# A change to a kernel

A Trainium2 kernel in Tile for eight cores. Each change is traced through the code before it is run; then its result is given, and at the end why.

## The inputs

From the reference program:

~~~python
D_MODEL = 2048
BATCH = 1
SEQ = 512
DEPTH = 1
N_MIXERS = 3
HEAD_DIM = 64
N_HEADS = D_MODEL // HEAD_DIM
N_KV = N_HEADS // 8
GQA_GROUP = N_HEADS // N_KV
Q_DIM = N_HEADS * HEAD_DIM
KV_DIM = N_KV * HEAD_DIM
ATTN_SCALE = HEAD_DIM ** -0.5
BLOCK = 128
SWA_WINDOW = 128
DIL_PATTERNS = ((128, 1), (512, 4), (2048, 16))
N_DIL = len(DIL_PATTERNS)
IDX_HEADS = 16
IDX_DIM = 64
TOPK_MAX = 256
D_FF = 256 * math.ceil(8 * D_MODEL / (3 * 256))
DEEPNORM_ALPHA = (2 * DEPTH) ** 0.25
DEEPNORM_BETA = (8 * DEPTH) ** -0.25
LN_EPS = 1e-5
A_IN = Q_DIM + 2 * KV_DIM
B_IN = N_DIL * (Q_DIM + 2 * KV_DIM)
C_SPLITS = (Q_DIM, Q_DIM + KV_DIM, Q_DIM + 2 * KV_DIM,
            Q_DIM + 2 * KV_DIM + IDX_HEADS * IDX_DIM,
            Q_DIM + 2 * KV_DIM + IDX_HEADS * IDX_DIM + IDX_DIM)
C_IN = C_SPLITS[-1] + IDX_HEADS
kernel_name = 'hybrid_swa_dilated_dsa_deepnorm'
_drawn_inputs = setup_float32
def setup_float32(seed: int = 0) -> dict:
    key = jax.random.key(0)
    ks = jax.random.split(key, 12)
    n_a, n_b, n_c = (_n_layers_of(m) for m in range(N_MIXERS))
    def nrm(k, shape, scale):
        return jax.random.normal(k, shape, jnp.float32) * scale
    out_scale = Q_DIM ** -0.5 * DEEPNORM_BETA
    return {
        'x': nrm(ks[0], (BATCH, SEQ, D_MODEL), 1.0),
        'a_w_in': nrm(ks[1], (n_a, D_MODEL, A_IN), D_MODEL ** -0.5),
        'a_sinks': nrm(ks[2], (n_a, N_HEADS), 0.5),
        'a_w_out': nrm(ks[3], (n_a, Q_DIM, D_MODEL), out_scale),
        'b_w_in': nrm(ks[4], (n_b, D_MODEL, B_IN), D_MODEL ** -0.5),
        'b_w_out': nrm(ks[5], (n_b, Q_DIM, D_MODEL), out_scale),
        'c_w_in': nrm(ks[6], (n_c, D_MODEL, C_IN), D_MODEL ** -0.5),
        'c_w_out': nrm(ks[7], (n_c, Q_DIM, D_MODEL), out_scale),
        'ln_g': 1.0 + nrm(ks[8], (DEPTH, 2, D_MODEL), 0.02),
        'ln_b': nrm(ks[9], (DEPTH, 2, D_MODEL), 0.02),
        'ffn_w_gate_up': nrm(ks[10], (DEPTH, D_MODEL, 2 * D_FF), D_MODEL ** -0.5),
        'ffn_w_down': nrm(ks[11], (DEPTH, D_FF, D_MODEL), D_FF ** -0.5 * DEEPNORM_BETA),
    }
def setup_float32(seed=0):
    import zlib
    import numpy as np
    out = dict(_drawn_inputs(seed))
    spreads = {}
    factors = {'a_sinks': 3.987}
    for name, (base, spread) in spreads.items():
        noise = np.random.default_rng([zlib.crc32(name.encode()), seed]).standard_normal(out[name].shape)
        drawn = base * np.exp(spread * noise) if base else spread * noise
        out[name] = __import__('jax').numpy.asarray(drawn.astype(out[name].dtype))
    for name, factor in factors.items():
        out[name] = (out[name] * factor).astype(out[name].dtype)
    return out
def setup_inputs():
    return {k: jnp.asarray(v).astype(jnp.bfloat16) for k, v in setup_float32(0).items()}
~~~

## The kernel

This version passes the check below.

~~~python
import numpy as np
import concourse.bass as bass
from concourse import mybir
BF = mybir.dt.bfloat16
F32 = mybir.dt.float32
A = mybir.AluOpType
F = mybir.ActivationFunctionType
AX = mybir.AxisListType
ALPHA = float(2.0 ** 0.25)
EPS = 1e-5
D = 2048
KC = 16
NQ = 4
ALL = [list(range(8))]
def input_shard_spec():
    eight = ("core_a", "core_b", "hbm")
    return {
        "a_sinks": (None, eight),
        "a_w_out": (None, None, eight),
        "ffn_w_down": (None, None, eight),
    }
def kernel(tc, ins, outs):
    with tc.manual_schedule():
        _body(tc, ins, outs)
def _body(tc, ins, outs):
    nc = tc.nc
    x, w_in, sinks = ins["x"], ins["a_w_in"], ins["a_sinks"]
    w_out, w_gu, w_dn = ins["a_w_out"], ins["ffn_w_gate_up"], ins["ffn_w_down"]
    ln_g, ln_b = ins["ln_g"], ins["ln_b"]
    out = outs[0]
    slopes_np = (2.0 ** (-8.0 * np.arange(1, 33) / 32)).astype(np.float32).reshape(8, 4)
    slopes_d = nc.inline_tensor(slopes_np, name="alibi_slopes")
    def bs(q):
        return slice(q * 128, (q + 1) * 128)
    def kp(ap):
        return ap.rearrange("(k p) c -> p k c", p=128)
    def after(inst, dep):
        tc.add_manual_dep(inst.ins, dep.ins.name, mybir.DependencyInfo(mybir.DependencyClass.Sync, mybir.DependencyReason.DATA), reason="load order")
    with (
        tc.sbuf_pool(name="w", bufs=1) as wp,
        tc.sbuf_pool(name="c", bufs=1) as cp,
        tc.sbuf_pool(name="t", bufs=2) as tp,
        tc.sbuf_pool(name="cc", bufs=1) as ccp,
        tc.psum_pool(name="ps", bufs=1) as pp,
    ):
        def ps(shape, dt, tag):
            return pp.tile(shape, dt, name="ps_" + tag, tag=tag, bufs={"tr": 2, "sc": 2, "mm": 3, "st": 1}[tag])
        oT = [ccp.tile([128, 8, 2, 128], BF, name=f"oT{q}") for q in range(NQ)]
        zT = ccp.tile([128, NQ, KC, 130], BF, name="zT")
        st = ccp.tile([128, NQ, 8, 2], F32, name="st")
        hTa = ccp.tile([128, 40, 512], BF, name="hTa")
        hT = [hTa[:, 8 * j:8 * j + 8, :] for j in range(5)]
        xT = hTa[:, 0:16, :]
        hTt = ccp.tile([128, 8, 256], BF, name="hTt")
        st2 = ccp.tile([128, NQ, 8, 6], F32, name="st2")
        wkv = hTa[:, 36:40, :].rearrange("p a (s c) -> p (a s) c", s=4).rearrange("p (s k) c -> p s k c", k=2)
        yall = [oT[t][:].rearrange("p r c f -> p r (c f)") for t in range(NQ)]
        shared = [t[:] for t in oT] + [zT[:], st[:], hTa[:], hTt[:], st2[:]]
        with tc.collective(replica_groups=ALL, shared_outs=shared, sems=30) as cc:
            sems = list(cc.sems)
            def send(dst, src, pat, kind="repeat"):
                s = sems.pop(0)
                inc = cc.remote_dma_broadcast_einops(dst, src, remote_sem=s, **{kind: pat})
                cc.wait_inc(s, inc, acquire=[dst])
            def ld(o, i, eng=None):
                return (eng or nc.sync).dma_start(out=o, in_=i)
            front_cm = tc.sbuf_pool(name="front", bufs=1)
            fp = front_cm.__enter__()
            wq = fp.tile([128, KC, 256], BF, name="wq")
            wo = fp.tile([128, KC, 256], BF, name="wo")
            wg = wp.tile([128, KC, 640], BF, name="wg")
            wu = wp.tile([128, KC, 640], BF, name="wu")
            wt = wp.tile([128, KC, 256], BF, name="wt")
            wuf = wu[:].rearrange("p k c -> p (k c)")
            kvr = wuf[:, 0:1024].rearrange("p (k c) -> p k c", k=2)
            kvd = wuf[:, 1024:3072].rearrange("p (s k c) -> p s k c", s=8, k=2)
            xs = [wt[:, 8 * q:8 * q + 8, :].rearrange("p a f -> p (a f)") for q in range(2)]
            xs += [hTa[:, 16 + 4 * q:20 + 4 * q, :].rearrange("p a f -> p (a f)") for q in range(2)]
            ld(xs[0], x[0, 0:128, :])
            sp = nc.sync.partition_id()
            ld(kvr, w_in[0, bass.ds(sp * 256, 256), 2048:2560].rearrange("(k p) c -> p k c", p=128))
            for i in range(4):
                ld(wq[:, 4 * i:4 * i + 4, :], kp(w_in[0, 512 * i:512 * i + 512, bass.ds(sp * 256, 256)]))
            for q in range(1, NQ):
                ld(xs[q], x[0, q * 128:(q + 1) * 128, :])
            for i in range(2):
                ld(wo[:, 8 * i:8 * i + 8, :], kp(w_out[0, 1024 * i:1024 * i + 1024, :]))
            ap_ = nc.scalar.partition_id()
            slope = cp.tile([128, 4], F32, name="slope")
            ld(slope[:], slopes_d[bass.ds(ap_, 1), :].rearrange("a h -> (a h)").partition_broadcast(128), nc.scalar)
            sk_b = cp.tile([128, 4], BF, name="sk_b")
            ld(sk_b[:], sinks[0, :].partition_broadcast(128), nc.scalar)
            gbr = cp.tile([36, 128], BF, name="gbr")
            ld(gbr[0:16, :], ln_g[0, 0, :].rearrange("(k p) -> k p", p=128), nc.scalar)
            ld(gbr[16:32, :], ln_b[0, 0, :].rearrange("(k p) -> k p", p=128), nc.scalar)
            ld(gbr[32:34, :], ln_g[0, 0, bass.ds(ap_ * 256, 256)].rearrange("(k p) -> k p", p=128), nc.scalar)
            ld(gbr[34:36, :], ln_b[0, 0, bass.ds(ap_ * 256, 256)].rearrange("(k p) -> k p", p=128), nc.scalar)
            warm = cp.tile([128, 512], BF, name="warm")
            nc.vector.memset(warm[:], 0.0)
            ident_b = cp.tile([128, 128], BF, name="ident_b")
            nc.vector.memset(ident_b[:], 0.0)
            nc.gpsimd.affine_select(out=ident_b[:], in_=ident_b[:], compare_op=A.not_equal, fill=1.0, base=0, pattern=[[-1, 128]], channel_multiplier=1)
            ones_b = cp.tile([128, 128], BF, name="ones_b")
            nc.vector.memset(ones_b[:], 1.0)
            mhalf = cp.tile([128, 2], F32, name="mhalf")
            nc.vector.memset(mhalf[:], -0.5)
            for kk in range(2):
                for part in range(2):
                    o = kvd[:, :, kk, part * 64:part * 64 + 64].rearrange("p (g b) c -> p g b c", b=2)
                    i = kvr[:, kk, part * 256:part * 256 + 256].rearrange("p (g c) -> p g c", g=4).unsqueeze(2).to_broadcast([128, 4, 2, 64])
                    nc.vector.tensor_copy(o, i)
            send(wkv, kvd, "R p S k c -> S p R k c", kind="rearrange")
            dm = cp.tile([128, 256], F32, name="dm")
            nc.gpsimd.iota(dm[:], pattern=[[-1, 256]], base=128, channel_multiplier=1, allow_small_or_imprecise_dtypes=True)
            nc.gpsimd.affine_select(out=dm[:], in_=dm[:], compare_op=A.is_ge, fill=1e30, base=128, pattern=[[-1, 256]], channel_multiplier=1)
            nc.gpsimd.affine_select(out=dm[:], in_=dm[:], compare_op=A.is_ge, fill=1e30, base=-1, pattern=[[1, 256]], channel_multiplier=-1)
            bias = cp.tile([128, 4, 256], F32, name="bias")
            sink = cp.tile([128, 4], F32, name="sink")
            qT = cp.tile([128, 2, 512], BF, name="qT")
            kT = cp.tile([128, 512], BF, name="kT")
            v = cp.tile([128, NQ, 64], BF, name="v")
            def transposes(q):
                for hf in range(2):
                    p = ps([128, 8, 128], BF, "tr")
                    for k in range(8):
                        kk = hf * 8 + k
                        nc.tensor.transpose(p[:, k, :], xs[q][:, kk * 128:(kk + 1) * 128], ident_b[:])
                    if hf == 0:
                        nc.vector.tensor_copy(xT[:, 0:8, bs(q)], p[:])
                    else:
                        nc.scalar.copy(xT[:, 8:16, bs(q)], p[:])
            wkk = hTa[:, 28:32, :].rearrange("p a (s c) -> p (a s) c", s=4)
            def qproj(q):
                p = ps([128, 2, 128], F32, "mm")
                for c in range(2):
                    for k in range(KC):
                        nc.tensor.matmul(p[:, c, :], lhsT=wq[:, k, c * 128:(c + 1) * 128], rhs=xT[:, k, bs(q)], start=(k == 0), stop=(k == KC - 1))
                nc.scalar.activation(out=qT[:, :, bs(q)], in_=p[:], func=F.Copy, scale=-0.125)
            def kvproj(q):
                p = ps([128, 192], F32, "mm")
                for k in range(KC):
                    nc.tensor.matmul(p[:, 0:128], lhsT=wkk[:, k, :], rhs=xT[:, k, bs(q)], start=(k == 0), stop=(k == KC - 1))
                for k in range(KC):
                    nc.tensor.matmul(p[:, 128:192], lhsT=xT[:, k, bs(q)], rhs=wkv[:, k // 2, k % 2, 64:128], start=(k == 0), stop=(k == KC - 1))
                nc.vector.tensor_copy(kT[:, bs(q)], p[:, 0:128])
                nc.vector.tensor_copy(v[:, q, :], p[:, 128:192])
            att = {}
            def scores(n):
                k0 = 0 if n else 1
                W = (2 - k0) * 128
                ks = slice((n - 1 + k0) * 128, (n + 1) * 128)
                s_sb = tp.tile([128, 4, 256], F32, name="s_sb")
                nm = tp.tile([128, 4], F32, name="nm")
                den = tp.tile([128, 4], F32, name="den")
                pb = tp.tile([128, 4, 256], BF, name="pb")
                for h in range(4):
                    j = h % 2
                    if j == 0:
                        sp2 = ps([128, 2, 256], F32, "sc")
                    sp_ = sp2[:, j, :]
                    nc.tensor.matmul(sp_[:, 0:W], lhsT=qT[64 * j:64 * j + 64, h // 2, bs(n)], rhs=kT[64 * j:64 * j + 64, ks], start=True, stop=True)
                    nc.vector.tensor_tensor_reduce(out=s_sb[:, h, 0:W], in0=sp_[:, 0:W], in1=bias[:, h, k0 * 128:256], scale=1.0,
                                                   scalar=sink[:, h:h + 1], op0=A.add, op1=A.min, accum_out=nm[:, h:h + 1])
                    nc.scalar.activation(out=pb[:, h, 0:W], in_=s_sb[:, h, 0:W], func=F.Exp, scale=-1.0, bias=nm[:, h:h + 1], accum_out=den[:, h:h + 1])
                att[n] = (pb, k0, W, nm, den)
            def normalize(n):
                pb, k0, W, nm, den = att[n]
                es = tp.tile([128, 4], F32, name="es")
                r = tp.tile([128, 4], F32, name="r")
                nc.vector.tensor_tensor(out=es[:], in0=nm[:], in1=sink[:], op=A.subtract)
                nc.scalar.activation(out=es[:], in_=es[:], func=F.Exp)
                nc.vector.tensor_tensor(out=r[:], in0=den[:], in1=es[:], op=A.add)
                nc.vector.reciprocal(out=r[:], in_=r[:])
                for h in range(4):
                    nc.vector.tensor_scalar(out=pb[:, h, 0:W], in0=pb[:, h, 0:W], scalar1=r[:, h:h + 1], scalar2=None, op0=A.mult)
                att[n] = (pb, k0)
            def ptrans(n):
                pb, k0 = att[n]
                pt = tp.tile([128, 2, 4, 128], BF, name="pt")
                for kb in range(2 - k0):
                    pt_ps = ps([128, 4, 128], BF, "tr")
                    for h in range(4):
                        nc.tensor.transpose(pt_ps[:, h, :], pb[:, h, kb * 128:(kb + 1) * 128], ident_b[:])
                    if kb == 0:
                        nc.scalar.copy(pt[:, kb], pt_ps[:])
                    else:
                        nc.vector.tensor_copy(pt[:, kb], pt_ps[:])
                att[n] = (pt, k0)
            marks = {}
            def pv(n):
                pt, k0 = att[n]
                nk = 2 - k0
                o_ps = ps([128, 2, 128], F32, "st")
                for j in range(2):
                    for kb in range(nk):
                        nc.tensor.matmul(o_ps[64 * j:64 * j + 64, :, :], lhsT=v[:, n - nk + 1 + kb, :], rhs=pt[:, kb, j::2, :],
                                         start=(kb == 0), stop=(kb == nk - 1))
                oo = tp.tile([128, 2, 128], BF, name="oo")
                marks["o", n] = nc.scalar.copy(oo[:], o_ps[:])
                send(oT[n][:], oo[:], "R p c f -> S p R c f")
            vpid = nc.vector.partition_id()
            bc = cp.tile([128, NQ, 2, 128], F32, name="bc")
            ax1 = cp.tile([128, NQ, 2, 128], BF, name="ax1")
            zk = [cp.tile([128, 2, 128], BF, name=f"zk{q}") for q in range(NQ)]
            gbc = cp.tile([128, 36], F32, name="gbc")
            gba = cp.tile([128, 4], F32, name="gba")
            def outproj(q):
                p = ps([128, 2, 128], F32, "mm")
                for c in range(2):
                    for k in range(KC):
                        nc.tensor.matmul(p[:, c, :], lhsT=wo[:, k, c * 128:(c + 1) * 128], rhs=oT[q][:, k // 2, k % 2, :], start=(k == 0), stop=(k == KC - 1))
                z = zk[q]
                nc.vector.scalar_tensor_tensor(out=z[:], in0=xT[:, bass.ds(vpid * 2, 2), bs(q)], scalar=ALPHA, in1=p[:], op0=A.mult, op1=A.add)
                zg = tp.tile([128, 2, 128], BF, name="zg")
                for c in range(2):
                    marks["z", q] = nc.vector.tensor_scalar(out=zg[:, c, :], in0=z[:, c, :], scalar1=gbc[:, 32 + c:33 + c], scalar2=None, op0=A.mult)
                send(zT[:, q, :, 0:128].rearrange("p (r c) f -> p r c f", c=2), zg[:], "R p c f -> S p R c f")
            def stats(q):
                z = zk[q]
                z2 = tp.tile([128, 2, 128], BF, name="z2")
                nc.scalar.activation(out=z2[:], in_=z[:], func=F.Square)
                sps = ps([128, 2], F32, "st")
                for c in range(2):
                    nc.tensor.matmul(sps[:, 0:1], lhsT=z[:, c, :], rhs=ones_b[:, 0:1], start=(c == 0), stop=(c == 1))
                for c in range(2):
                    nc.tensor.matmul(sps[:, 1:2], lhsT=z2[:, c, :], rhs=ones_b[:, 0:1], start=(c == 0), stop=(c == 1))
                so = tp.tile([128, 2], F32, name="so")
                marks["s", q] = nc.vector.tensor_copy(so[:], sps[:])
                send(st[:, q], so[:], "R p f -> S p R f")
            dgs = {}
            def ln1(q):
                mv = tp.tile([128, 2, 2], F32, name="mv")
                nc.vector.tensor_reduce(out=mv[:], in_=st[:, q:q + 2].rearrange("p q r f -> p q f r"), axis=AX.X, op=A.add)
                nc.vector.tensor_scalar(out=mv[:], in0=mv[:], scalar1=1.0 / D, scalar2=None, op0=A.mult)
                t = tp.tile([128, 2], F32, name="t1")
                nc.vector.tensor_tensor(out=t[:], in0=mv[:, :, 0], in1=mv[:, :, 0], op=A.mult)
                rs = tp.tile([128, 2], F32, name="rs1")
                nc.vector.scalar_tensor_tensor(out=rs[:], in0=mv[:, :, 1], scalar=EPS, in1=t[:], op0=A.add, op1=A.subtract)
                nc.gpsimd.tensor_tensor(out=mv[:, :, 1], in0=rs[:], in1=mhalf[:], op=A.pow)
                hi = tp.tile([128, 2, 2], BF, name="hi")
                nc.vector.tensor_copy(hi[:], mv[:])
                lo = tp.tile([128, 2, 2], F32, name="lo")
                nc.vector.tensor_tensor(out=lo[:], in0=mv[:], in1=hi[:], op=A.subtract)
                hif = tp.tile([128, 2, 2], F32, name="hif")
                nc.vector.tensor_copy(hif[:], hi[:])
                for qq in range(2):
                    dg = tp.tile([128, 2, 2, 128], BF, name="dg")
                    for a, src in enumerate((hif, lo)):
                        for i in range(2):
                            nc.vector.tensor_scalar(out=dg[:, a, i, :], in0=ident_b[:], scalar1=src[:, qq, i:i + 1], scalar2=None, op0=A.mult)
                    dgs[q + qq] = dg
            def ln1_bc(q0):
                for q in (q0, q0 + 1):
                    dg = dgs[q]
                    p = ps([128, 2, 128], F32, "st")
                    for a in range(2):
                        nc.tensor.matmul(p[:], lhsT=ones_b[:], rhs=dg[:, a], start=(a == 0), stop=(a == 1))
                    nc.scalar.copy(bc[:, q], p[:])
            def resid(q):
                for c in range(2):
                    t2 = tp.tile([128, 128], F32, name="t2")
                    nc.gpsimd.tensor_tensor(out=t2[:], in0=zk[q][:, c, :], in1=bc[:, q, 0, :], op=A.subtract)
                    nc.gpsimd.tensor_tensor(out=t2[:], in0=t2[:], in1=bc[:, q, 1, :], op=A.mult)
                    nc.gpsimd.tensor_scalar(out=ax1[:, q, c, :], in0=t2[:], scalar1=gba[:, c:c + 1], scalar2=gba[:, 2 + c:3 + c], op0=A.mult, op1=A.add)
            csb = cp.tile([128, 12, 2], F32, name="csb")
            csrc = {}
            def up(w, j, i, hf, tag):
                p = ps([128, 258], F32, tag)
                n0 = 130 if hf == 0 else 128
                for qq in range(2):
                    q = hf * 2 + qq
                    N = 130 if q == 0 else 128
                    o0 = n0 if qq else 0
                    for k in range(KC):
                        nc.tensor.matmul(p[:, o0:o0 + N], lhsT=w[:, k, j * 128:(j + 1) * 128], rhs=zT[:, q, k, 0:N], start=(k == 0), stop=(k == KC - 1))
                if hf == 0:
                    csrc[2 * j + i] = p
                    return bass.AP(tensor=p[:].tensor, offset=p[:].offset, ap=[p[:].ap[0], [130, 2], [1, 128]])
                return p[:, 0:256].rearrange("p (q t) -> p q t", t=128)
            def evac(j, pg, pu, mu, rstd, hout):
                vals = []
                for i, ps_ in ((0, pg), (1, pu)):
                    p = csrc.pop(2 * j + i, None)
                    if p is not None:
                        nc.vector.tensor_scalar(out=csb[:, 2 * j + i, 0:1], in0=p[:, 128:129], scalar1=-1.0, scalar2=None, op0=A.mult)
                        nc.vector.tensor_copy(csb[:, 2 * j + i, 1:2], p[:, 129:130])
                    a = tp.tile([128, 256], F32, name=f"ev{i}")
                    av = a[:].rearrange("p (q t) -> p q t", t=128)
                    nc.vector.scalar_tensor_tensor(out=av, in0=mu, scalar=csb[:, 2 * j + i, 0:1], in1=ps_, op0=A.mult, op1=A.add)
                    nc.vector.tensor_tensor(out=av, in0=av, in1=rstd, op=A.mult)
                    vals.append(a)
                sg = tp.tile([128, 256], F32, name="sg")
                nc.scalar.activation(out=sg[:], in_=vals[0][:], func=F.Silu, bias=csb[:, 2 * j, 1:2])
                return nc.vector.scalar_tensor_tensor(out=hout, in0=vals[1][:], scalar=csb[:, 2 * j + 1, 1:2], in1=sg[:], op0=A.add, op1=A.mult)
            hjs = {}
            def evac_own(j, hf, pg, pu):
                if hf == 0:
                    hjs[j] = tp.tile([128, 512], BF, name="hj", bufs=3)
                marks["h", j] = evac(j, pg, pu, bc[:, 2 * hf:2 * hf + 2, 0, :], bc[:, 2 * hf:2 * hf + 2, 1, :], hjs[j][:, hf * 256:(hf + 1) * 256])
                if hf == 1:
                    send(hT[j], hjs[j][:], "R p f -> S p R f")
            def warmup(n):
                p = ps([128, 512], F32, "mm")
                for i in range(n):
                    nc.tensor.matmul(p[:], lhsT=warm[:, 0:128], rhs=warm[:], start=True, stop=True)
            warmup(6)
            transposes(0)
            nc.vector.tensor_scalar(out=sink[:], in0=sk_b[:], scalar1=-1.0, scalar2=None, op0=A.mult)
            for h in range(4):
                nc.vector.tensor_scalar(out=bias[:, h, :], in0=dm[:], scalar1=slope[:, h:h + 1], scalar2=None, op0=A.mult)
            nc.scalar.copy(wkk[:, :, 0:64], wkv.rearrange("p s k c -> p (s k) c")[:, :, 0:64])
            nc.vector.tensor_copy(wkk[:, :, 64:128], wkv.rearrange("p s k c -> p (s k) c")[:, :, 0:64])
            ld(wg[:, :, 0:256], kp(w_gu[0, :, bass.ds(sp * 640, 256)]))
            ld(wu[:, :, 0:256], kp(w_gu[0, :, bass.ds(sp * 640 + 5632, 256)]))
            warmup(5)
            qproj(0)
            kvproj(0)
            transposes(1)
            qproj(1)
            scores(0)
            transposes(2)
            kvproj(1)
            normalize(0)
            qproj(2)
            scores(1)
            transposes(3)
            ptrans(0)
            kvproj(2)
            normalize(1)
            pv(0)
            qproj(3)
            scores(2)
            ptrans(1)
            kvproj(3)
            normalize(2)
            pv(1)
            gb_ps = ps([128, 36], BF, "tr")
            nc.tensor.transpose(gb_ps[:], gbr[:], ident_b[0:36, 0:36])
            nc.vector.tensor_copy(gbc[:], gb_ps[:])
            nc.vector.tensor_scalar(out=gba[:], in0=gbc[:, 32:36], scalar1=ALPHA, scalar2=None, op0=A.mult)
            nc.vector.tensor_copy(zT[:, 0, :, 128:130], gbc[:, 0:32].rearrange("p (t k) -> p k t", t=2))
            scores(3)
            outproj(0)
            ptrans(2)
            pv(2)
            normalize(3)
            outproj(1)
            ptrans(3)
            stats(0)
            pv(3)
            stats(1)
            outproj(2)
            ln1(0)
            g0 = up(wg, 0, 0, 0, "mm")
            stats(2)
            outproj(3)
            u0 = up(wu, 0, 1, 0, "sc")
            ln1_bc(0)
            stats(3)
            evac_own(0, 0, g0, u0)
            g1 = up(wg, 1, 0, 0, "mm")
            ln1(2)
            u1 = up(wu, 1, 1, 0, "sc")
            evac_own(1, 0, g1, u1)
            for w, o in ((wg, 0), (wu, 5632)):
                for kh in range(2):
                    l = ld(w[:, 8 * kh:8 * kh + 8, 256:640], kp(w_gu[0, 1024 * kh:1024 * kh + 1024, bass.ds(sp * 640 + (o + 256), 384)]))
                    after(l, marks["s", 3])
            for i in range(2):
                ld(wt[:, :, 128 * i:128 * i + 128], kp(w_gu[0, :, bass.ds((sp // 2) * 128 + (5120 + 5632 * i), 128)]))
            g2 = cp.tile([128, 256], BF, name="g2")
            ld(g2[:], ln_g[0, 1, bass.ds(sp * 256, 256)].partition_broadcast(128))
            b2 = cp.tile([128, 256], BF, name="b2")
            ld(b2[:], ln_b[0, 1, bass.ds(sp * 256, 256)].partition_broadcast(128))
            for j in range(2):
                g = up(wg, j, 0, 1, "mm")
                u = up(wu, j, 1, 1, "sc")
                if j == 0:
                    ln1_bc(2)
                evac_own(j, 1, g, u)
            front_cm.__exit__(None, None, None)
            with tc.sbuf_pool(name="back", bufs=1, reuse_waits="tile") as bp:
                wd = bp.tile([128, 44, 256], BF, name="wd")
                for i in range(4):
                    l = ld(wd[:, i * 11:(i + 1) * 11, :], kp(w_dn[0, i * 1408:(i + 1) * 1408, :]))
                    after(l, marks["h", 1])
                resid(0)
                resid(1)
                def own(j):
                    for hf in range(2):
                        tag = "mm" if hf == 0 else "sc"
                        g = up(wg, j, 0, hf, tag)
                        u = up(wu, j, 1, hf, tag)
                        evac_own(j, hf, g, u)
                own(2)
                resid(2)
                resid(3)
                ht = tp.tile([128, 256], BF, name="ht")
                thalf = nc.tensor.partition_id() % 2
                vhalf = vpid % 2
                pss = []
                for i in range(2):
                    p = ps([128, 258], F32, "mm")
                    for qq in range(2):
                        for k in range(KC):
                            nc.tensor.matmul(p[:, qq * 128:(qq + 1) * 128], lhsT=wt[:, k, i * 128:(i + 1) * 128],
                                             rhs=zT[:, bass.ds(thalf * 2 + qq, 1), k, 0:128], start=(k == 0), stop=(k == KC - 1))
                    for k in range(KC):
                        nc.tensor.matmul(p[:, 256:258], lhsT=wt[:, k, i * 128:(i + 1) * 128], rhs=zT[:, 0, k, 128:130], start=(k == 0), stop=(k == KC - 1))
                    nc.vector.tensor_scalar(out=csb[:, 10 + i, 0:1], in0=p[:, 256:257], scalar1=-1.0, scalar2=None, op0=A.mult)
                    nc.vector.tensor_copy(csb[:, 10 + i, 1:2], p[:, 257:258])
                    pss.append(p[:, 0:256].rearrange("p (q t) -> p q t", t=128))
                evac(5, pss[0], pss[1], bc[:, bass.ds(vhalf * 2, 2), 0, :], bc[:, bass.ds(vhalf * 2, 2), 1, :], ht[:])
                send(hTt[:], ht[:], "R p f -> S p R f")
                own(3)
                own(4)
                dps = {}
                def down(t, js, first, last):
                    if first:
                        dps[t] = ps([128, 256], F32, "tr" if t < 2 else "mm")
                    p = dps[t]
                    mms = []
                    for j in js:
                        if j == 5:
                            mms += [(hTt[:, 2 * i + t // 2, (t % 2) * 128:(t % 2) * 128 + 128], wd[:, 40 + i, :], p[:]) for i in range(4)]
                            mms += [(ax1[:, t, c, :], ident_b[:], p[:, c * 128:(c + 1) * 128]) for c in range(2)]
                        else:
                            mms += [(hT[j][:, r, bs(t)], wd[:, 5 * r + j, :], p[:]) for r in range(8)]
                    for i, (l_, r_, o_) in enumerate(mms):
                        nc.tensor.matmul(o_, lhsT=l_, rhs=r_, start=(first and i == 0), stop=(last and i == len(mms) - 1), skip_group_check=True)
                fin = {}
                def fin1(t):
                    s6 = tp.tile([128, 6], F32, name="s6")
                    nc.vector.bn_stats(out=s6[:], in_=dps[t][:])
                    send(st2[:, t], s6[:], "R p f -> S p R f")
                def fin2(t):
                    p = dps[t]
                    mv = tp.tile([128, 2], F32, name="mv2")
                    nc.vector.bn_aggr(out=mv[:], in_=st2[:, t].rearrange("p r f -> p (r f)"))
                    rs = tp.tile([128, 1], F32, name="rs2")
                    nc.vector.tensor_scalar(out=rs[:], in0=mv[:, 1:2], scalar1=EPS, scalar2=None, op0=A.add)
                    nc.gpsimd.tensor_tensor(out=rs[:], in0=rs[:], in1=mhalf[:, 0:1], op=A.pow)
                    y1 = tp.tile([128, 256], F32, name="y1")
                    nc.vector.scalar_tensor_tensor(out=y1[:], in0=p[:], scalar=mv[:, 0:1], in1=g2[:], op0=A.subtract, op1=A.mult)
                    y2 = tp.tile([128, 256], BF, name="y2")
                    nc.vector.scalar_tensor_tensor(out=y2[:], in0=y1[:], scalar=rs[:], in1=b2[:], op0=A.mult, op1=A.add)
                    send(yall[t], y2[:], "R p f -> S p R f")
                    nc.sync.dma_start(out=out[0, t * 128:(t + 1) * 128, :], in_=yall[t].rearrange("p r f -> p (r f)"))
                early = [0, 1, 2, 5, 3]
                down(0, early, True, False)
                down(1, early, True, False)
                down(0, [4], False, True)
                fin1(0)
                down(1, [4], False, True)
                fin1(1)
                fin2(0)
                down(2, early + [4], True, True)
                fin2(1)
                fin1(2)
                fin2(2)
                down(3, early + [4], True, True)
                fin1(3)
                fin2(3)
~~~

## The check

Each version is built for the chip and then run in the instruction-level simulator with its race detector on. The run must end, and the outputs must be finite and agree with the reference within bounds. A version can fail by a data race, a semaphore race, a deadlock, NaN or inf, wrong values, a read of memory that it has not written, or a refusal by the build. The simulator fills memory that was never written with NaN and refuses most reads of bytes that still belong to an earlier tile. Tile gives a tile its slot at its first write; tiles of one tag take their slots in the order in which the code first writes them, while other ready work may be reordered; a deadlock over slots is found when the kernel is built.

## Change 1, to the kernel above

~~~diff
--- before.py
+++ after.py
@@ -157,8 +157,9 @@
                     j = h % 2
                     if j == 0:
                         sp2 = ps([128, 2, 256], F32, "sc")
+                        for i in range(2):
+                            nc.tensor.matmul(sp2[:, i, 0:W], lhsT=qT[64 * i:64 * i + 64, h // 2, bs(n)], rhs=kT[64 * i:64 * i + 64, ks], start=True, stop=True)
                     sp_ = sp2[:, j, :]
-                    nc.tensor.matmul(sp_[:, 0:W], lhsT=qT[64 * j:64 * j + 64, h // 2, bs(n)], rhs=kT[64 * j:64 * j + 64, ks], start=True, stop=True)
                     nc.vector.tensor_tensor_reduce(out=s_sb[:, h, 0:W], in0=sp_[:, 0:W], in1=bias[:, h, k0 * 128:256], scale=1.0,
                                                    scalar=sink[:, h:h + 1], op0=A.add, op1=A.min, accum_out=nm[:, h:h + 1])
                     nc.scalar.activation(out=pb[:, h, 0:W], in_=s_sb[:, h, 0:W], func=F.Exp, scale=-1.0, bias=nm[:, h:h + 1], accum_out=den[:, h:h + 1])
~~~

### Trace

1. There is one hunk, in `scores(n)`. The matmul that ran once per `h` is deleted. A loop `for i in range(2)` now runs only when `j == 0`, writing `sp2[:, 0, 0:W]` and `sp2[:, 1, 0:W]` back to back. Touched: pool tag "sc" (bufs 2), `qT`, `kT`, and the order of TensorE against the VectorE read `tensor_tensor_reduce`. No semaphore named in the code, no DMA and no tile shape changes.

2. Indices. With h=0, `h // 2` is 0, and i=0,1 take `qT[0:64, 0]` and `qT[64:128, 0]`, which the old code used for h=0 and h=1. With h=2, `h // 2` is 1, and i=0,1 give the heads that old h=2 and h=3 gave. `kT[64 * i:64 * i + 64, ks]` matches the old `64 * j`. The new `i` shadows nothing in `scores`. The values intended are the same, head for head.

3. Shapes and coverage. For n=0: k0=1, W=128, `ks` = 0:128. The matmuls write columns 0:128 of halves 0 and 1, and VectorE reads `sp_[:, 0:W]`, the same 128 columns. For n=1: k0=0, W=256, `ks` = 0:256. For n=3: `ks` = 256:512, W=256. `kT` for those blocks was written by `kvproj(n-1)` and `kvproj(n)`, called before `scores(n)`: `kvproj(3)` stands before `scores(3)`, and `kvproj(0)` before `scores(0)`. No unwritten byte is read.

4. Accumulation bits. Each matmul has `start=True, stop=True`, so the second clears the bank's has_written bits, not its data. Half 0 is already a finished single-matmul group and nothing adds to it afterwards. The values in half 0 survive the second `start`.

5. Slots. `sp2` is still first written at j=0, by one tile per pair of heads; `scores` draws two "sc" tiles per call as before. Both reads of a tile come before the next tile is first used in the code. The release order is unchanged, so no slot cycle is added.

6. Banks. `sp2` is [128, 2, 256] F32, or 2 x 256 x 4 = 2048 bytes per partition, one whole PSUM bank. Both halves lie in it, on the same 128 output partitions, hence in the same four quadrants.

7. Row tiles. The operands of i=0 start at partition 0 with K=64, and those of i=1 start at partition 64 with K=64. The row tile follows from the operands' start partition, so the two matmuls sit in different row groups, rows 0-63 and 64-127. Question: can they run at the same time into that one bank? The Trainium skill's TensorE page says matmuls on different row groups run concurrently, starting a few ns apart. Its PSUM page says different row tiles may not access one bank at once, that software must synchronise them, and that doing so raises PSUM_COLLISION, or gives silently wrong sums for tiny widths.

8. What separated them before? Old order for h=0,1: matmul into half 0, VectorE `tensor_tensor_reduce` reading half 0, matmul into half 1. Tile serializes a same-bank pair on two engines, so the second matmul waited for the VectorE read, which waited for the first matmul. That chain ordered the two row tiles by completion. In the new code nothing stands between i=0 and i=1: both are TensorE, and Tile gives two TensorE instructions queue order only, which does not suffice across row tiles. `manual_schedule` adds no wait in the printed lines.

9. Trips. n=0, h=0: i=0 writes 128 columns and i=1 follows at once in the same bank. n=0, h=2 repeats it in the other "sc" slot. n=1 to 3 do so with 256 columns. All eight pairs are exposed, far above the four-column width at which the error is raised. The suspicion stands.

10. Other places. VectorE's reads of either half now wait for both matmuls by bank, which is safe. In `pv`, `o_ps[64 * j:64 * j + 64]` splits columns and partitions with a full K of 128; those are column tiles, which may share a bank on disjoint partitions. The two consecutive "sc" tiles are different banks, so i=1 of one pair next to i=0 of the next does not meet it.

11. Weighing. Values, coverage, slots and bits hold. The single fault is the unordered pair of row-tile writes into one PSUM bank, met first in `scores(0)`. The forecast is a PSUM bank conflict reported by the race detector; the remaining doubt is whether it models row-tile overlap.

Verdict before the run: it fails with a data race (chance of passing: 14 in 100).

### Result

The version failed with a data race.

~~~text
concourse.bass_interp.WorkerRaceCondition: Worker process crashed during simulation: 1 (exit code 1), 2 (exit code 1), 3 (exit code 1), 4 (exit code 1), 5 (exit code 1), 6 (exit code 1), 7 (exit code 1), 8 (exit code 1)
Worker 1 raised bass_rust.PsumBankConflict: PSUM bank conflict (core 0): PE WRITE(ps_sc_365) and the earlier PE WRITE(ps_sc_365) both use PSUM bank 5, partitions 0-31, and nothing orders them: the earlier instruction is PE instruction #280 and engine PE is only synchronized with PE instructions through #214. PSUM collision: two Tensor Engine matmuls from different row tiles (stationary operands at SBUF partitions 0 and 64, tiling mode 64x128) write the same PSUM bank quadrant (partitions 0-127 and 0-127) without ordering. The PE array runs different row tiles of one tiling mode concurrently; o [cut]
Prior Instruction I-366 :  PE Matmult out=[dt.float32@ps_sc_365_set:[[512, 128], [1, 128]]] in=[dt.bfloat16@kT_183_set:[[512, 64], [1, 128]], dt.bfloat16@qT_182_set:[[1024, 64], [1, 128]]] start_tensor_calc=True stop_tensor_calc=True tile_size=(64, 128) tile_position=(0, 0) ldweights=False  layer=timed_kernel
Current Instruction I-367 :  PE Matmult out=[dt.float32@ps_sc_365_set+256:[[512, 128], [1, 128]]] in=[dt.bfloat16@kT_183_set+32768:[[512, 64], [1, 128]], dt.bfloat16@qT_182_set+65536:[[1024, 64], [1, 128]]] start_tensor_calc=True stop_tensor_calc=True tile_size=(64, 128) tile_position=(64, 0) ldweights=False  update:S[PE_88]+=2 layer=timed_kernel
Prior Instruction Traceback:
File "kernel.py", line 24, in kernel
_body(tc, ins, outs)
File "kernel.py", line 321, in _body
scores(0)
File "kernel.py", line 161, in scores
nc.tensor.matmul(sp2[:, i, 0:W], lhsT=qT[64 * i:64 * i + 64, h // 2, bs(n)], rhs=kT[64 * i:64 * i + 64, ks], start=True, stop
~~~

## Trying a fix

Steps 7 and 8 found it: I-366 and I-367, row tiles at partitions 0 and 64, both write ps_sc_365, bank 5, while PE is synchronized only through #214. A repair must give each row tile its own bank; a wait would undo the pairing.

~~~diff
--- before.py
+++ after.py
@@ -157,8 +157,8 @@
                     j = h % 2
                     if j == 0:
-                        sp2 = ps([128, 2, 256], F32, "sc")
+                        sp2 = [ps([128, 256], F32, "sc") for _ in range(2)]
                         for i in range(2):
-                            nc.tensor.matmul(sp2[:, i, 0:W], lhsT=qT[64 * i:64 * i + 64, h // 2, bs(n)], rhs=kT[64 * i:64 * i + 64, ks], start=True, stop=True)
-                    sp_ = sp2[:, j, :]
+                            nc.tensor.matmul(sp2[i][:, 0:W], lhsT=qT[64 * i:64 * i + 64, h // 2, bs(n)], rhs=kT[64 * i:64 * i + 64, ks], start=True, stop=True)
+                    sp_ = sp2[j]
                     nc.vector.tensor_tensor_reduce(out=s_sb[:, h, 0:W], in0=sp_[:, 0:W], in1=bias[:, h, k0 * 128:256], scale=1.0,
                                                    scalar=sink[:, h:h + 1], op0=A.add, op1=A.min, accum_out=nm[:, h:h + 1])
~~~

Two live "sc" tiles lie in different banks, so the paired matmuls no longer meet. The next pair reuses a slot only after VectorE has read it, and that read follows its matmul. The new risk is slots: four tiles per call through bufs 2. Each pair is written and read in order before the next, so no cycle forms. PSUM stays at 2 + 2 + 3 + 1 = 8 banks, since tiles are padded to a bank. Chance of passing: 93 in 100.

The patched version passed the check.

The run confirms that separate "sc" tiles remove the conflict and that two slots suffice without a deadlock; the patched version was not run on a chip. The patch cures the fault and keeps the pair back to back in program order. It gives up an overlap: a pair now fills both slots, so each matmul of the next pair waits for VectorE's read of the tile that held its slot, where in change 1 one pair could be written while the other was read. A read may therefore still fall between the two matmuls of a later pair.

## Why change 1 failed

The Trainium skill's PSUM page decides the case: different row tiles may not write one bank at the same time, and software has to order them. Before the change, the `tensor_tensor_reduce` of half 0 stood between the two matmuls, and same-bank serialization across engines made the second wait for it. A chip would be harmed: that page measured error 1004 at four or more columns, and these matmuls write 128 or 256.

The trace in hindsight. The forecast of the trace was right, and steps 7 and 8 decided it. The doubt in step 11, whether the checker models row-tile overlap, is settled: it does.

To carry over. When matmuls with K below 128 are grouped together, check the start partitions of their operands against their output banks: two row tiles of one tiling mode writing one bank and quadrant need a completion wait between them, such as one carried by an intervening read, or an explicit drain, or separate PSUM tiles.
